# A change to a kernel

A Trainium2 kernel in raw Bass. Each change is traced through the code before it is run; then its result is given, and at the end why.

## The inputs

From the reference program:

~~~python
D_MODEL = 1024
BATCH = 1
SEQ = 512
DEPTH = 2
DEC_BATCH = 8
DEC_SEQ = 1
PAST_LEN = 512
PAGE_SIZE = 128
N_MIXERS = 2
N_HEADS = 16
HEAD_DIM = D_MODEL // N_HEADS
D_FF = 2816
CONV_WIDTH = 31
D_PLE = 256
Q_BLOCK = 128
RMS_EPS = 1e-6
LN_EPS = 1e-5
LOGIT_BIAS_INIT = -7.0
N_ATTN_LAYERS = (DEPTH + 1) // 2
N_CONV_LAYERS = DEPTH // 2
kernel_name = "stickbreaking_conformer_macaron_step"
~~~

The reference program's inputs, by name, type and shape:

~~~text
x_prompt: float32 [1, 512, 1024]
x_sample: float32 [8, 1, 1024]
cache_k: float32 [1, 40, 128, 16, 64]
cache_v: float32 [1, 40, 128, 16, 64]
state_conv: float32 [1, 8, 30, 1024]
page_table: int32 [8, 4]
p_prompt: float32 [2, 1, 512, 256]
p_sample: float32 [2, 8, 1, 256]
norm_ffn1: float32 [2, 1024]
ffn1_wg: float32 [2, 1024, 2816]
ffn1_wu: float32 [2, 1024, 2816]
ffn1_wd: float32 [2, 2816, 1024]
norm_mix: float32 [2, 1024]
attn_w_qkv: float32 [1, 1024, 3072]
attn_q_norm: float32 [1, 64]
attn_k_norm: float32 [1, 64]
attn_logit_bias: float32 [1, 16]
attn_w_o: float32 [1, 1024, 1024]
conv_w_in: float32 [1, 1024, 2048]
conv_w_dw: float32 [1, 31, 1024]
conv_b_dw: float32 [1, 1024]
conv_ln_g: float32 [1, 1024]
conv_ln_b: float32 [1, 1024]
conv_w_out: float32 [1, 1024, 1024]
norm_ffn2: float32 [2, 1024]
ffn2_wg: float32 [2, 1024, 2816]
ffn2_wu: float32 [2, 1024, 2816]
ffn2_wd: float32 [2, 2816, 1024]
norm_ple: float32 [2, 1024]
ple_w_gate: float32 [2, 1024, 1024]
ple_w_proj: float32 [2, 256, 1024]
~~~

## The kernel

This version passes the check below. Parts that the changes do not touch are left out, as marked.

~~~python
from contextlib import ExitStack
import concourse.bass as bass
from concourse import mybir
F32 = mybir.dt.float32
F32R = mybir.dt.float32r
BF16 = mybir.dt.bfloat16
I32 = mybir.dt.int32
ACT = mybir.ActivationFunctionType
ALU = mybir.AluOpType
AX = mybir.AxisListType
ds = bass.ds
P = 128
D = 1024
KD = D // P
# ... lines 15 to 19 left out
NS = 8
# ... lines 21 to 24 left out
NP = KD
PG = 4
UNITS = 5
TAPS = 31
PAD = TAPS - 1
# ... lines 30 to 42 left out
def build(nc, io):
    ctx = ExitStack()
    with ctx:
        def sb(name, shape, dt=F32):
            return ctx.enter_context(nc.sbuf_tensor(name, shape, dt))
        def sem(name):
            return ctx.enter_context(nc.semaphore(name))
# ... lines 50 to 90 left out
        (o_hi, o_lo, k_f, sg_p, sg_m, a_t, kc, vc, zs, runs, aw) = phase_memory(
            ("o_hi", [P, KD, T], F32R), ("o_lo", [P, KD, T], F32R), ("k_f", [P, T], F32),
            ("sg_p", [P, UNITS, TP], F32), ("sg_m", [P, 4, TP], F32), ("a_t", [P, 2, 4, 3, P], F32),
            ("kc", [P, PG, D], F32), ("vc", [P, PG, D], F32),
            ("zs", [P, 2, PG, NH], F32), ("runs", [P, PG, NH], F32), ("aw", [P, 2, PG, Q], F32))
        q_all, = phase_memory(("q_all", [P, KD, T], F32))
        conv_kept = (("g_last", [P, KD, PAD + NS], F32), ("y", [P, KD, T], F32), ("cv_tok", [PAD + NS, D], F32))
        g_last, y, cv_tok, mean_4, g_pad, g4, diag4, own_a, own_b, st_rows, st = phase_memory(
            *conv_kept, ("mean_4", [P, T], F32), ("g_pad", [P, 2, PAD + TP], F32), ("g4", [P, 2, 4, GW], F32), ("diag4", [P, KD, 4, GROUPS, Q], F32),
            ("own_a", [P, 2, TP], F32), ("own_b", [P, 2, TP], F32),
            ("st_rows", [4 * PAD, 2, D], F32), ("st", [P, KD, NS, PAD], F32))
# ... lines 102 to 111 left out
        q_bc = p_tok[:, :, :].rearrange("p n f -> p (n f)")
# ... lines 113 to 117 left out
        g_rows = nc.dram_tensor("g_rows", (2, P, PAD + TP), F32, kind="Internal").ap()
# ... lines 119 to 201 left out
        def load_slab(sp, n, j, src, kt):
            sp.wait_ge(slab_lo, n - 1)
            dst = w_raw[:, j, 0:kt * P].rearrange("p (k c) -> p k c", k=kt)
            sp.dma_start(dst, src).then_inc(slab_in[j], 16)
# ... lines 206 to 232 left out
        def x_post_dve(dve, at_, layer, which, m):
            dve.wait_ge(h_hi_ok, at_["xt"] + m + 1)
            dve.scalar_tensor_tensor(h_lo[:, ds(m, 1), :].rearrange("p a t -> p (a t)"),
                                     x[:, ds(m, 1), :].rearrange("p a t -> p (a t)"), gain_col(layer, which, m),
                                     h_hi[:, ds(m, 1), :].rearrange("p a t -> p (a t)").bitcast(F32),
                                     ALU.mult, ALU.subtract).then_inc(h_lo_ok, 1)
# ... lines 239 to 259 left out
        def scaled(dve, out, s, n):
            dve.wait_ge(slab_used, n + 1)
            dve.tensor_tensor(halves(out), slot(s), halves(rms[:, :]), ALU.mult).then_inc(evac, 1)
        def add_to_x(dve, s, n, m, factor):
            dve.wait_ge(slab_used, n + 1)
            xm = x[:, ds(m, 1), :].rearrange("p a (b n) -> p (a b) n", b=2)
            dve.scalar_tensor_tensor(xm, slot(s), factor, xm, ALU.mult, ALU.add).then_inc(evac, 1)
        def slab_src(w, m, k0=0, kt=KD):
            return w.rearrange("(k p) f -> p k f", p=P)[:, k0:k0 + kt, ds(m * P, P)]
        def up_sp(sp, a, layer, wg, wu):
            n0 = a["slab"]
            with sp.Fori(1 if n0 == 0 else 0, KF) as f:
                for j, w in ((0, wg), (1, wu)):
                    load_slab(sp, n0 + 2 * f + j, j, slab_src(w[layer], f), KD)
# ... lines 274 to 280 left out
        def hidden_dve(dve, a, f):
            dve.wait_ge(act_fn, a["fn"] + f + 1)
            dve.wait_ge(evac, a["tile"] + 2 * f + 2)
            dve.tensor_tensor(s_prod[:, :], s_act[:, :], s_up[:, :], ALU.mult).then_inc(prod_ok, 1)
# ... lines 285 to 288 left out
        def up_act(act, a, prev):
            n0 = a["slab"]
            for j in range(2) if prev else ():
                if n0:
                    split_hi(act, n0 + j, n0 // 2, j)
                elif j:
# ... lines 295 to 348 left out
        def to_x_sp(sp, a, spt, w, loaded=0):
            n0 = a["slab"]
            with sp.Fori(loaded // 2, KD * spt // 2) as step:
                m = 2 // spt * step
                for j in range(2):
                    src = slab_src(w, m, j * KH, KH) if spt == 2 else slab_src(w, m + j)
                    load_slab(sp, n0 + spt * m + j, j, src, KH if spt == 2 else KD)
# ... lines 356 to 419 left out
        def load_sp(sp):
# ... lines 421 to 430 left out
            for j, w in ((0, io["ffn1_wg"]), (1, io["ffn1_wu"])):
                sp.dma_start(w_raw[:, j, 0:KD * P].rearrange("p (k c) -> p k c", k=KD),
                             slab_src(w[0], 0)).then_inc(slab_in[j], 16)
# ... lines 434 to 495 left out
        def load_dve(dve):
# ... lines 497 to 511 left out
            dve.tensor_scalar(minus_bias[:, :], ps[:, 2, 1, 0:NH], -1.0, None, ALU.mult).then_inc(vec_ok, 1)
            dve.tensor_scalar(qk_gain[:, 0:1], qk_gain[:, 0:1], HD ** -0.5, None, ALU.mult).then_inc(vec_ok, 1)
# ... lines 514 to 558 left out
        k_cache_in = [sem(f"k_cache_in{g}") for g in range(PG)]
# ... lines 560 to 568 left out
        q_bc_in = sem("q_bc_in")
# ... lines 570 to 575 left out
        kq_ok = sem("kq_ok")
# ... lines 577 to 588 left out
        zw_ok = sem("zw_ok")
# ... lines 590 to 594 left out
        sv_ok = sem("sv_ok")
# ... lines 596 to 620 left out
        def attn_sp(sp):
            n0 = M["slab"]
            def kv(hp, c):
                load_slab(sp, n0 + NP + 2 * hp + c, c, qkv_src(1 + c, hp), KD)
            def page_of(cache, dst, done, b, g):
                page = sp.value_load(pages[0:1, b * PG + g:b * PG + g + 1], min_val=0, max_val=cache.shape[1] - 1)
                rows = cache[0].rearrange("n p h d -> n p (h d)")[ds(page, 1), :, :]
                sp.dma_start(dst[:, g, :], rows.rearrange("a p f -> p (a f)")).then_inc(done[g], 16)
            def k_page(b, g):
                page_of(io["cache_k"], kc, k_cache_in, b, g)
            def v_page(b, g):
                page_of(io["cache_v"], vc, v_cache_in, b, g)
            def q_spread(b):
                sp.dma_start(q_bc, q_rows[b:b + 1, :].broadcast_to([P, D])).then_inc(q_bc_in, 16)
            for m in range(NP):
                load_slab(sp, n0 + m, m % 2, qkv_src(0, m), KD)
            sp.wait_ge(first_in[3], 16)
            sp.wait_ge(slab_used, n0)
            for g in range(PG):
                k_page(0, g)
            for g in range(PG):
                v_page(0, g)
            for hp in range(2):
                for c in range(2):
                    kv(hp, c)
            for c in range(2):
                sp.wait_ge(qt_ok, c + 1)
                sp.dma_start(q_rows[:, c * TP:(c + 1) * TP], q_row[c]).then_inc(q_rows_in, 16)
            sp.wait_ge(q_rows_in, 32)
            q_spread(0)
            def next_keys(b):
                sp.wait_ge(kp_ok, kp_count(b - 1, PG - 1))
                if b > 1:
                    sp.wait_ge(kq_ok, PG * b - kp_count(b - 1, PG - 1))
                q_spread(b)
# ... lines 656 to 666 stand in the diff
                        v_page(hp - 1, g)
                if hp + 2 < NP:
                    kv(hp + 2, 1)
                elif hp + 2 == NP:
# ... lines 671 to 676 stand in the diff
                    for g in range(PG):
                        sp.wait_ge(zs_ok, 5 * (NS - 1) + g + 1)
                        page_of(io["cache_v"], kc, k_cache_in, NS - 1, g)
        def attn_pe(pe):
            n0, t0 = M["slab"], M["tile"]
            def part(n, j, s, kts, wait_k=None):
                return products(pe, slot(s), j, 0, kts, h_hi, h_lo, 0, kts[0] == 0, kts[-1] == KD - 1, wait_k)
            def whole(n, j, wait_k=None):
                pe.wait_ge(slab_lo, n + 1)
                pe.wait_ge(evac, t0 - n0 + n - 1)
                part(n, j, j, range(KD), wait_k).then_inc(slab_used, 1)
            def head_sums(m, c, s):
                pe.wait_ge(sq_qk, m + 1)
                for b in range(2):
                    ins = pe.matmul(ps[:, s, b, 0:HALF], head_ones[:, :], square[:, c, b * HALF:(b + 1) * HALF],
                                    start=True, stop=True)
                ins.then_inc(head_mm, 1)
            whole(n0, 0, lambda k: pe.wait_ge(h_lo_ok, M["xt"] - KD + k + 1))
            pe.wait_ge(evac, t0)
            stat_pe(pe, M)
            whole(n0 + 1, 1)
            head_sums(0, 0, 2)
            whole(n0 + 2, 0)
            pe.wait_ge(rms_ok, M["norm"] + 1)
            head_sums(1, 1, 3)
            whole(n0 + 3, 1)
            pe.wait_ge(head_log, 1)
            head_sums(2, 0, 2)
            with pe.Fori(2, NP // 2) as half:
                for j in range(2):
                    m = 2 * half + j
# ... lines 708 to 722 left out
            def k_turned(hp):
                if hp:
                    pe.wait_ge(zw_ok, 4 * hp)
# ... lines 726 to 732 left out
            def bank_free(hp, use):
# ... lines 734 to 741 left out
                elif use_ < OS:
                    pe.wait_ge(at_ok, UNITS * hp_ + use_ - TURNED + 1)
                elif use_ == OS:
# ... lines 745 to 800 left out
            def sample_values(b):
                pe.wait_ge(aw_ok, b + 1)
                pe.wait_ge(sv_ok, 2 * b)
                v = vc if b < NS - 1 else kc
                for g in range(PG):
                    if b < NS - 1:
                        pe.wait_ge(v_cache_in[g], 16 * b + 16)
                    else:
                        pe.wait_ge(k_cache_in[g], 16 * NS + 16)
                for c in range(2):
                    for g in range(PG):
                        ins = pe.matmul(sv_banks(b)[c][g * Q:(g + 1) * Q, :], aw[:, b % 2, g, :], v[:, g, c * TP:(c + 1) * TP],
                                        start=True, stop=True)
                ins.then_inc(sv_mm, 1)
            def sample_output(b):
                pe.wait_ge(sv_ok, 2 * b + 2)
# ... lines 817 to 824 left out
            def sample_sums(b):
                pe.wait_ge(zw_ok, 4 * b + 3)
                if b + 1 < NP:
                    pe.wait_ge(head_log, NP + b + 2)
                pe.matmul(cs_ps, from_here[:, :], sps[:, :, :].rearrange("p g c -> p (g c)"), start=True, stop=False)
                pe.matmul(cs_ps[:, 0:(PG - 1) * NH], ones[:, :],
                          runs[:, 0:PG - 1, :].rearrange("p g c -> p (g c)"), start=False, stop=True).then_inc(cs_mm, 1)
            def chunk(hp, c):
                s = c // 4
                n = n0 + NP + 2 * hp + 2 + s
                if c % 4 == 0:
                    pe.wait_ge(slab_lo, n + 1)
                    pe.wait_ge(evac, t0 + NP + 2 * hp + 1 + s)
                    if s:
                        pe.wait_ge(vt_ok, 2 * hp + 2)
                        if hp >= 2:
                            pe.wait_ge(sv_ok, 2 * hp - 2)
                    else:
                        pe.wait_ge(kt_ok, 2 * hp + 2)
                        if hp:
                            pe.wait_ge(zw_ok, 4 * hp)
# ... lines 846 to 851 left out
                        pe.wait_ge(o_lo_ok, hp)
                    products(pe, slot(s), s, 0, range(c % 4 * 2, min(c % 4 * 2 + 2, KD - 1)), o_hi, o_lo, 0,
                             c % 4 == 0, False, None, (0,))
            whole(n0 + NP, 0)
            pe.wait_ge(head_log, NP - 2)
            head_sums(NP - 1, 1, 3)
            whole(n0 + NP + 1, 1)
            k_sums(0)
            q_turned()
            k_turned(0)
            pe.wait_ge(const_ok, 10)
            for hp in range(NP - 1):
                scores(hp, (0, 1))
                scores(hp, (2, 3))
                v_turned(hp)
                scores_last(hp)
                chunk(hp, 0)
                chunk(hp, 1)
                if hp >= 2:
                    pe.wait_ge(vt_ok, 2 * hp + 2)
                    sample_values(hp - 2)
                chunk(hp, 2)
                chunk(hp, 3)
                turned(hp, 0)
                turned(hp, 1)
                turned(hp, 2)
                turned(hp, 3)
                chunk(hp, 4)
                k_sums(hp + 1)
                turned(hp, 4)
                chunk(hp, 5)
# ... lines 883 to 893 stand in the diff
            v_turned(hp)
            scores_last(hp)
            chunk(hp, 0)
            chunk(hp, 1)
            pe.wait_ge(vt_ok, 2 * hp + 2)
            sample_values(hp - 2)
            chunk(hp, 2)
# ... lines 901 to 918 stand in the diff
            chunk(hp, 7)
            sample_output(hp)
        def attn_out_pe(pe):
            n0, t0 = at["mixout", 0]["slab"], at["mixout", 0]["tile"]
            pe.wait_ge(o_lo_ok, NP)
            for m in range(2):
                products(pe, slot(m), m, 0, range(KD - 1, KD), o_hi, o_lo, 0, False, True, None, (0,))
            pe.wait_ge(os_lo_ok, NS)
            for m in range(2):
                products(pe, slot(m), m, 0, range(KD), o_hi, o_lo, 0, True, True, None, (1,)).then_inc(slab_used, 1)
            with pe.Fori(1, KD // 2) as half:
                for j in range(2):
                    m = 2 * half + j
                    pe.wait_ge(slab_lo, n0 + m + 1)
                    pe.wait_ge(evac, t0 + m - 1)
                    products(pe, slot(j), j, 0, range(KD), o_hi, o_lo, 0, True, True).then_inc(slab_used, 1)
        def attn_act(act, prev):
            n0, t0 = M["slab"], M["tile"]
            def squares(m, src, c, t):
                act.wait_ge(evac, t + 1)
                act.activation(square[:, c, :], src[:, :], ACT.Square).then_inc(sq_qk, 1)
            def factor(m, s, dst):
                if not isinstance(m, int) or m:
                    act.wait_ge(head_r, m)
                act.wait_ge(head_mm, m + 1)
                act.activation(halves(log_ms[:, :]), slot(s), ACT.Ln, scale=1.0 / HD, bias=eps[:, 0:1]).then_inc(head_log, 1)
                act.wait_ge(head_log, m + 1)
                act.activation(dst[:, :], log_ms[:, :], ACT.Exp, scale=-0.5).then_inc(head_r, 1)
            def q_step(m, half, j):
                split_hi(act, n0 + m, n0 // 2 + half, j)
                squares(m - 2, q_at(j), j, t0 + m - 2)
# ... lines 950 to 1026 left out
            def sample_exp(b):
                act.wait_ge(zw_ok, 4 * b + 4)
# ... lines 1029 to 1032 left out
            def sample_softplus(b):
                act.wait_ge(zs_ok, 5 * b + 5)
                if b:
                    act.wait_ge(zw_ok, 4 * b - 3)
# ... lines 1037 to 1050 left out
            def next_v(hp):
                split_hi(act, n0 + NP + 2 * hp + 3, (n0 + NP) // 2 + hp + 1, 1)
# ... lines 1053 to 1056 left out
            for hp in range(NP - 1):
# ... lines 1058 to 1063 left out
                next_v(hp)
# ... lines 1065 to 1088 left out
            next_v(hp)
# ... lines 1090 to 1102 left out
        def attn_dve(dve, prev_evac, prev_lo):
            n0, t0 = M["slab"], M["tile"]
            def normed(m, dst, src, factor, c):
                dve.wait_ge(head_r, m + 1)
                dve.scalar_tensor_tensor(dst, src[:, :], qk_gain[:, c:c + 1], factor[:, :],
                                         ALU.mult, ALU.mult).then_inc(qk_ok, 1)
# ... lines 1109 to 1111 left out
            def q_step(m, j):
                if not isinstance(m, int) or m > 4:
                    dve.wait_ge(qk_ok, m - 3)
                elif m == 4:
# ... lines 1116 to 1123 left out
                prev_lo(j)
            dve.wait_ge(rms_ok, M["norm"] + 1)
            for m in range(2, 6):
                q_step(m, m % 2)
            with dve.Fori(3, NP // 2 + 1) as half:
                for j in range(2):
                    q_step(2 * half + j, j)
            q_normed(NP - 1, 1)
            def k_evac(hp):
                dve.wait_ge(qk_ok, NP + hp)
                scaled(dve, k_raw[:, :], 0, n0 + NP + 2 * hp)
            def v_evac(hp):
                if hp:
                    dve.wait_ge(vt_mm, hp)
                scaled(dve, v_f[:, :], 1, n0 + NP + 2 * hp + 1)
            def ready(hp):
                dve.wait_ge(evac, t0 + NP + 2 * hp + 1)
                if hp:
                    dve.wait_ge(z_mm, UNITS * hp)
                    dve.wait_ge(kt_mm, hp)
                normed(NP + hp, k_f[:, :], k_raw, qk_r, 1)
            def later_product(hp, u):
                n = UNITS * hp + u
                dve.wait_ge(sm_ok, n + 1)
                for hd, i, c in UNIT[u]:
                    m = sg_m[:, n % 4, c:c + (i + 1) * P][:, ::-1]
                    ins = dve.tensor_tensor_scan(m, m, zero[:, :].broadcast_to([P, (i + 1) * P]), 1.0, ALU.mult, ALU.max)
                ins.then_inc(scan_ok, 1)
            def weights(hp, u):
                n = UNITS * hp + u
                dve.wait_ge(scan_ok, n + 1)
# ... lines 1155 to 1167 stand in the diff
                    dve.wait_ge(zw_ok, 4 * b - 4)
                dve.tensor_reduce(zs[:, b % 2, g, :], kc[:, g, :].rearrange("p (h d) -> p h d", d=HD),
                                  AX.X, ALU.add).then_inc(zs_ok, 1)
            def page_bias(b):
                z = zs[:, b % 2, :, :]
                dve.wait_ge(zs_ok, 5 * b + 4)
                dve.tensor_tensor(z, z, bias[:, :].unsqueeze(1).broadcast_to([P, PG, NH]), ALU.add).then_inc(zs_ok, 1)
            def page_sums(b):
                dve.wait_ge(ls_ok, 3 * b + 3)
                if b:
                    dve.wait_ge(cs_mm, b)
                dve.scalar_tensor_tensor(sps[:, :, :], zs[:, b % 2, :, :], 0.0, ls[:, :, :],
                                         ALU.max, ALU.add).then_inc(zw_ok, 1)
                dve.wait_ge(zw_ok, 4 * b + 1)
                dve.tensor_tensor(runs[:, 1, :], sps[:, 2, :], sps[:, 3, :], ALU.add).then_inc(zw_ok, 1)
                dve.tensor_copy(runs[:, 2, :], sps[:, 3, :])
                dve.wait_ge(zw_ok, 4 * b + 2)
                dve.tensor_tensor(runs[:, 0, :], runs[:, 1, :], sps[:, 1, :], ALU.add).then_inc(zw_ok, 1)
            def page_weights(b):
                z = zs[:, b % 2, :, :].rearrange("p g c -> p (g c)")
                dve.wait_ge(cs_mm, b + 1)
                dve.tensor_tensor(z, z, cs_ps, ALU.subtract).then_inc(zw_ok, 1)
            def sample_own(b):
                dve.wait_ge(sv_mm, b + 1)
                if b:
                    dve.wait_ge(os_mm, b)
                for c in range(2):
                    dve.tensor_tensor(own_heads[c].rearrange("p j (h d) -> p j h d", d=HD),
                                      sv_banks(b)[c].rearrange("p (j h d) -> p j h d", j=2, d=HD),
                                      head_at[:, c * KD:(c + 1) * KD].rearrange("p (j h) -> p j h", j=2).unsqueeze(
                                          3).broadcast_to([P, 2, 4, HD]),
                                      ALU.mult).then_inc(sv_ok, 1)
            def sample_lo(b):
                dve.wait_ge(os_hi_ok, b + 1)
                dve.tensor_tensor(sample_at(o_lo, b), os_at(b), sample_at(o_hi, b).bitcast(F32),
                                  ALU.subtract).then_inc(os_lo_ok, 1)
            def next_k(hp):
                split_lo(dve, n0 + NP + 2 * hp + 4, 0)
            def next_v(hp):
                split_lo(dve, n0 + NP + 2 * hp + 3, 1)
            def pair_lo(hp):
                dve.wait_ge(o_hi_ok, hp + 1)
                dve.tensor_tensor(o_lo[:, ds(hp, 1), 0:TP].rearrange("p a t -> p (a t)"), bank(hp, OUT),
                                  o_hi[:, ds(hp, 1), 0:TP].rearrange("p a t -> p (a t)").bitcast(F32),
                                  ALU.subtract).then_inc(o_lo_ok, 1)
# ... lines 1213 to 1221 stand in the diff
                later_product(hp, 2)
                weights(hp, 1)
                later_product(hp, 3)
# ... lines 1225 to 1250 stand in the diff
                    next_v(hp)
                    page_sums(hp)
                    page_weights(hp)
                    sample_own(hp - 1)
                    sample_lo(hp - 2)
                    sample_lo(hp - 1)
                    pair_lo(hp)
                    sample_own(hp)
                    sample_lo(hp)
        def attn_pool(pool):
            pool.wait_ge(slab_used, M["slab"])
            pool.memset(aw[:, :, :, :], 0.0).then_inc(aw_set, 1)
            for b in range(NS):
                if not on_gpsimd(b, PG - 1):
                    continue
                pool.wait_ge(q_bc_in, 16 * b + 16)
                if b:
                    pool.wait_ge(a_ok, UNITS * b)
                for g in range(PG):
                    if on_gpsimd(b, g):
                        pool.wait_ge(k_cache_in[g], 16 * b + 16)
                        pool.tensor_tensor(kc[:, g, :], kc[:, g, :], q_bc, ALU.mult).then_inc(kp_ok, 1)
        C = at["mix", 1]
        state_in = sem("state_in")
        state_mm = sem("state_mm")
        state_ok = sem("state_ok")
        g_ok = sem("g_ok")
        g4_in = [sem("g4_in0"), sem("g4_in1")]
        diag4_ok = sem("diag4_ok")
        diag_rows_in = sem("diag_rows_in")
        diag4_in = [sem(f"diag4_in{k}") for k in range(KD)]
        taps_mm = sem("taps_mm")
        own_ok = sem("own_ok")
        y_ok = sem("y_ok")
        sum_ok = sem("sum_ok")
        st_prod = sem("st_prod")
        ys_ok = sem("ys_ok")
        ln_mm = sem("ln_mm")
        yc_ok = sem("yc_ok")
        ysq_ok = sem("ysq_ok")
        var_ok = sem("var_ok")
        yn_ok = sem("yn_ok")
        c_fn = sem("c_fn")
        c_hi_ok = sem("c_hi_ok")
        c_lo_ok = sem("c_lo_ok")
        tail_mm = sem("tail_mm")
# ... lines 1297 to 1302 stand in the diff
            def both(k):
                for c in range(2):
                    src = io["conv_w_in"][0].rearrange("(k p) f -> p k f", p=P)[:, :, ds(c * D + k * P, P)]
                    load_slab(sp, n0 + 2 * k + c, c, src, KD)
            def diag_back(k):
                sp.dma_start(diag4[:, k, :, :, :].rearrange("p g i c -> p (g i c)"), diag_rows[k]).then_inc(diag4_in[k], 16)
            both(0)
            both(1)
            sp.wait_ge(slab_used, n0)
            sp.wait_ge(diag_rows_in, 16 * KD)
            diag_back(0)
            diag_back(1)
            sp.dma_start(st_rows[:, :, :], io["state_conv"][0].rearrange("(a b) w f -> a (b w) f", a=2).rearrange(
                "a r f -> r a f")).then_inc(state_in, 16)
# ... lines 1317 to 1327 stand in the diff
        def conv_tail_sp(sp):
            sp.wait_ge(tail_ok, 1)
            sp.dma_start(io["new_conv_prompt"][0, 0], cv_tok[0:PAD, :]).then_inc(conv_out, 16)
            sp.dma_start(io["new_conv_sample"][0, :, PAD - 1, :], cv_tok[PAD:, :]).then_inc(conv_out, 16)
        def conv_pe(pe):
            n0, t0 = C["slab"], C["tile"]
            def tile(k, c, wait_h=False):
                pe.wait_ge(slab_lo, n0 + 2 * k + c + 1)
                pe.wait_ge(evac, t0 + 2 * k + c - 1)
                wait_k = (lambda k: pe.wait_ge(h_lo_ok, C["xt"] - KD + k + 1)) if wait_h else None
                products(pe, slot(c), c, 0, range(KD), h_hi, h_lo, 0, True, True, wait_k).then_inc(slab_used, 1)
            def taps_pe(k):
                pe.wait_ge(g4_in[k % 2], 64 * (k // 2 + 1))
                pe.wait_ge(diag4_in[k], 16)
                if k < 2:
                    pe.wait_ge(state_ok, 3)
                else:
                    pe.wait_ge(y_ok, k - 1)
                for i in range(GROUPS):
                    for g in range(4):
                        ins = pe.matmul(ps[g * Q:(g + 1) * Q, 3, k % 2, :], diag4[:, k, g, i, :],
                                        g4[:, k % 2, g, 4 * i:4 * i + TP], start=i == 0, stop=i == GROUPS - 1)
                ins.then_inc(taps_mm, 1)
            def across(s, src, first=True, last=True):
                for b in range(2):
                    ins = pe.matmul(slot(s)[:, b, :], ones[:, :], src[:, b * HALF:(b + 1) * HALF], start=first, stop=last)
                if last:
                    ins.then_inc(ln_mm, 1)
            tile(0, 0, True)
            pe.wait_ge(evac, t0)
            stat_pe(pe, C)
# ... lines 1359 to 1361 left out
            R = 4 * PAD
            for s in range(2):
                if s:
                    pe.wait_ge(rms_ok, C["norm"] + 1)
                for k in range(s * 4, s * 4 + 4):
                    for a in range(2):
                        ins = pe.transpose(ps[:, 2 + s, k // 2 % 2, (k % 2) * 2 * R + a * R:(k % 2) * 2 * R + (a + 1) * R],
                                           st_rows[:, a, k * P:(k + 1) * P], ident[0:R, 0:R])
# ... lines 1370 to 1381 left out
            for k in range(KD):
                ins = pe.transpose(ps[0:PAD + NS, 0, k // 4, k % 4 * P:(k % 4 + 1) * P], g_last[:, k, :], ident[:, :])
# ... lines 1384 to 1395 left out
        def conv_out_sp(sp):
# ... lines 1397 to 1401 left out
            for m in range(4, KD):
                load_slab(sp, CO["slab"] + m, m % 2, slab_src(w, m), KD)
# ... lines 1404 to 1466 left out
        def conv_act(act, prev):
# ... lines 1468 to 1494 left out
            act.activation(cv_tok[:, :], ps[0:PAD + NS, 0, :, :].rearrange("p b t -> p (b t)"), ACT.Copy).then_inc(tail_ok, 1)
# ... lines 1496 to 1509 left out
        def conv_dve(dve, prev_evac, prev_lo):
# ... lines 1511 to 1515 left out
            dve.memset(g_pad[:, :, 0:PAD], 0.0).then_inc(state_ok, 1)
            dve.wait_ge(rms_ok, C["norm"] + 1)
            def state():
                for s in range(2):
                    dve.wait_ge(state_mm, s + 1)
                    for b in range(2):
                        ins = dve.tensor_copy(st[:, s * 4 + b * 2:s * 4 + b * 2 + 2, :, :],
                                              ps[:, 2 + s, b, 0:2 * NS * PAD].rearrange("p (k b w) -> p k b w", k=2, b=NS))
                    ins.then_inc(state_ok, 1)
            def state_sum():
                dve.wait_ge(state_ok, 3)
                dve.tensor_tensor(st[:, :, :, :], st[:, :, :, :],
                                  taps[:, 0:PAD * KD].rearrange("p (w k) -> p k w", k=KD).unsqueeze(2).broadcast_to(
                                      [P, KD, NS, PAD]), ALU.mult).then_inc(st_prod, 1)
# ... lines 1530 to 1536 left out
            def gated(k):
# ... lines 1538 to 1540 left out
                dve.tensor_tensor(g_pad[:, k % 2, PAD:PAD + TP], s_up[:, 0:TP], s_act[:, 0:TP], ALU.mult).then_inc(g_ok, 1)
                dve.tensor_tensor(g_last[:, k, :], s_up[:, TP - PAD:T], s_act[:, TP - PAD:T], ALU.mult).then_inc(g_ok, 1)
# ... lines 1543 to 1548 left out
            def own_taps(k):
                o0 = (TAPS - TAPS_PE) * k
                for i, w in enumerate(range(TAPS_PE, TAPS)):
                    acc = (own_a, own_b)[i % 2][:, k % 2, :]
                    src = g_pad[:, k % 2, w:w + TP]
                    if i < 2:
                        dve.wait_ge(g_ok, 2 * k + 1)
                        ins = dve.tensor_scalar(acc, src, tap(w, k), gains[:, 8 * KD + k:8 * KD + k + 1] if i == 0 else None,
                                                ALU.mult, *((ALU.add,) if i == 0 else ()))
                    else:
                        dve.wait_ge(own_ok, o0 + i - 1)
                        ins = dve.scalar_tensor_tensor(acc, src, tap(w, k), acc, ALU.mult, ALU.add)
                    ins.then_inc(own_ok, 1)
            def finish(k):
# ... lines 1563 to 1568 left out
                dve.scalar_tensor_tensor(y[:, k, TP:T], g_last[:, k, PAD:], tap(PAD, k), y[:, k, TP:T], ALU.mult, ALU.add)
# ... lines 1570 to 1578 left out
            for k in range(1, KD):
# ... lines 1580 to 1591 left out
                if k == 5:
                    dve.wait_ge(ln_mm, 1)
                    dve.tensor_scalar(halves(mean_4[:, :]), slot(2), 2.0 / D, None, ALU.mult).then_inc(mean_4_ok, 1)
# ... lines 1595 to 1603 left out
            dve.scalar_tensor_tensor(halves(dev[:, :]), slot(2), 1.0 / D, halves(mean_4[:, :]),
                                     ALU.mult, ALU.subtract).then_inc(off_ok, 1)
            def centred(k):
# ... lines 1607 to 1609 left out
                if k < 5:
                    yk = halves(y[:, k, :])
                    dve.scalar_tensor_tensor(yk, slot(2), 1.0 / D, yk, ALU.mult, ALU.subtract).then_inc(yc_ok, 1)
# ... lines 1613 to 1617 left out
            dve.wait_ge(ln_mm, 3)
            dve.wait_ge(off_ok, 2)
            dve.scalar_tensor_tensor(halves(s_gate[:, :]), slot(1), 1.0 / D, halves(s_act[:, :]),
                                     ALU.mult, ALU.subtract).then_inc(off_ok, 1)
            dve.tensor_scalar(halves(dev[:, :]), slot(2), 1.0 / D, None, ALU.mult).then_inc(mean_ok, 1)
            centred(3)
            centred(4)
            dve.wait_ge(var_ok, 2)
            for k in range(KD):
                dve.wait_ge(yc_ok, k + 1)
                dve.scalar_tensor_tensor(y[:, k, :], y[:, k, :], -1.0, s_up[:, :], ALU.mult, ALU.mult).then_inc(yn_ok, 1)
                if 0 < k < 4:
                    centred(k + 4)
                if k:
                    conv_lo(dve, k - 1)
            conv_lo(dve, KD - 1)
        def conv_lo(dve, k):
            dve.wait_ge(c_hi_ok, k + 1)
            dve.tensor_tensor(c_lo[:, k, :], y[:, k, :], c_hi[:, k, :].bitcast(F32), ALU.subtract).then_inc(c_lo_ok, 1)
        def conv_pool(pool):
            pass
        def diags_pool(pool):
            n0 = at["up1", 1]["slab"]
            pool.wait_ge(slab_used, n0)
            pool.wait_ge(taps_rows_in, 16)
            for j in range(4):
                pool.dma_start(tap4[j * Q:(j + 1) * Q, :, :, :].rearrange("p g k i -> p g (k i)"),
                               taps_rows.rearrange("(g c) (j r) -> j c g r", g=4, j=4)[j]).then_inc(tap4_in, 16)
            pool.tensor_tensor(ident4[:, :], ident[:, 0:Q], ident[:, Q:2 * Q], ALU.add).then_inc(ident4_ok, 1)
            for g in (2, 3):
                pool.wait_ge(ident4_ok, g - 1)
# ... lines 1649 to 1654 stand in the diff
                    pool.wait_ge(diag_rows_in, 16 * k)
                pool.tensor_tensor(diag_made[:, :, :, :], ident4[:, :].unsqueeze(1).unsqueeze(1).broadcast_to([P, 4, GROUPS, Q]),
                                   tap4[:, :, k, :].unsqueeze(3).broadcast_to([P, 4, GROUPS, Q]), ALU.mult).then_inc(diag4_ok, 1)
                pool.wait_ge(diag4_ok, k + 1)
                pool.dma_start(diag_rows[k], diag_made[:, :, :, :].rearrange("p g i c -> p (g i c)")).then_inc(diag_rows_in, 16)
        def conv_sums_pool(pool):
            def add_y(k):
                pool.wait_ge(y_ok, k + 1)
                if k == 0:
                    pool.wait_ge(stat_mm, C["norm"] + 1)
                    pool.tensor_copy(y_sum[:, :], y[:, 0, :]).then_inc(y_sum_ok, 1)
                else:
                    pool.wait_ge(y_sum_ok, k)
                    if k == 4:
                        pool.wait_ge(ln_mm, 1)
                    pool.tensor_tensor(y_sum[:, :], y_sum[:, :], y[:, k, :], ALU.add).then_inc(y_sum_ok, 1)
            def add_d(k):
                pool.wait_ge(ysq_ok, k + 1)
                if k == 0:
                    pool.wait_ge(rms_ok, C["norm"] + 1)
                    pool.tensor_copy(d_sum[:, :], square[:, 0, :]).then_inc(d_sum_ok, 1)
                else:
                    pool.wait_ge(d_sum_ok, k)
                    pool.tensor_tensor(d_sum[:, :], d_sum[:, :], square[:, k % 2, :], ALU.add).then_inc(d_sum_ok, 1)
            def shifted(k):
                pool.wait_ge(g_ok, 2 * k + 1)
                if k >= 2:
                    pool.wait_ge(taps_mm, k - 1)
                pool.dma_start(g_rows[k % 2], g_pad[:, k % 2, :]).then_inc(g_rows_in, 16)
                pool.wait_ge(g_rows_in, 16 * k + 16)
                for j in range(4):
# ... lines 1686 to 1696 left out
        def ple_sp(sp, a, layer):
# ... lines 1698 to 1702 left out
            with sp.Fori(0, KD // 2) as half:
                for j in range(2):
                    load_slab(sp, n0 + 2 + 2 * half + j, j, slab_src(io["ple_w_gate"][layer], 2 * half + j), KD)
# ... lines 1706 to 1760 left out
        def ple_act(act, a, layer, prev):
# ... lines 1762 to 1791 left out
            for m in range(KD):
# ... lines 1793 to 1801 left out
                elif m >= 4:
# ... lines 1803 to 1810 left out
        def ple_dve(dve, a, layer, prev_evac, prev_lo):
# ... lines 1812 to 1830 left out
            for m in range(KD):
# ... lines 1832 to 1838 left out
                dve.tensor_tensor(s_prod[:, :], s_act[:, :], pp[:, m, :], ALU.mult).then_inc(prod_x, 1)
                dve.wait_ge(prod_x, KD * layer + m + 1)
                dve.tensor_tensor(x[:, m, :], x[:, m, :], s_prod[:, :], ALU.add).then_inc(x_new, 1)
            if layer == 0:
                for m in range(2, KD):
                    x_post_dve(dve, a, 1, 0, m)
                split_lo(dve, n0 + 3 + KD, 1)
        def ple_pool(pool, a):
            for m in range(KD):
                x_add_pool(pool, a, m, m % 2, m == 0)
        block = ctx.enter_context(nc.Block())
        LAYERS = range(2)
        @block.sync
        def _(sp):
            load_sp(sp)
            for layer in LAYERS:
                up_sp(sp, at["up1", layer], layer, io["ffn1_wg"], io["ffn1_wu"])
                to_x_sp(sp, at["down1", layer], 2, io["ffn1_wd"][layer])
                if layer == 0:
                    attn_sp(sp)
                    to_x_sp(sp, at["mixout", 0], 1, io["attn_w_o"][0], loaded=2)
                    sp.wait_ge(kp_ok, kp_count(NS - 1, PG - 1))
                    sp.wait_ge(kq_ok, PG * NS - kp_count(NS - 1, PG - 1))
                    sp.wait_ge(k_out, 32 * NP)
                    sp.wait_ge(v_out, 32 * NP)
                    load_p(sp, 0)
                else:
                    conv_sp(sp)
                    conv_out_sp(sp)
                    conv_tail_sp(sp)
                up_sp(sp, at["up2", layer], layer, io["ffn2_wg"], io["ffn2_wu"])
                to_x_sp(sp, at["down2", layer], 2, io["ffn2_wd"][layer])
# ... lines 1871 to 1877 stand in the diff
        def _(pool):
            load_pool(pool)
            add_squares_pool(pool, L)
            for layer in LAYERS:
                if layer == 1:
                    diags_pool(pool)
                add_squares_pool(pool, at["down1", layer])
                (attn_pool, conv_pool)[layer](pool)
                if layer == 1:
                    conv_sums_pool(pool)
                add_squares_pool(pool, at["mixout", layer])
                add_squares_pool(pool, at["down2", layer])
                if layer == 0:
                    ple_pool(pool, at["ple", 0])
        after = {}
        for layer in LAYERS:
            after["up1", layer] = after_up(at["up1", layer])
            after["up2", layer] = after_up(at["up2", layer])
            after["down1", layer] = after_to_x(at["down1", layer], 2, layer, 1, 0.5)
            after["mixout", layer] = after_to_x(at["mixout", layer], 1, layer, 2, 1.0)
            after["down2", layer] = after_to_x(at["down2", layer], 2, layer, 3, 0.5)
        load_act_part, load_lo_part = after_load()
        @block.scalar
        def _(act):
            load_act(act)
            for layer in LAYERS:
                up_act(act, at["up1", layer], load_act_part(act) if layer == 0 else None)
                to_x_act(act, at["down1", layer], 2, layer, 1, after["up1", layer][0](act))
                (attn_act, conv_act)[layer](act, after["down1", layer][0](act))
                if layer == 0:
                    act.wait_ge(k_out, 32 * NP)
                    act.wait_ge(v_out, 32 * NP)
# ... lines 1910 to 1916 stand in the diff
        @block.vector
        def _(dve):
            load_dve(dve)
            for layer in LAYERS:
                up_dve(dve, at["up1", layer], nothing, load_lo_part(dve) if layer == 0 else None)
                to_x_dve(dve, at["down1", layer], 2, layer, 1, 0.5, after["up1", layer][1](dve), after["up1", layer][2](dve))
                (attn_dve, conv_dve)[layer](dve, after["down1", layer][1](dve), after["down1", layer][2](dve))
                if layer == 0:
                    to_x_dve(dve, at["mixout", 0], 1, 0, 2, 1.0, None, None)
                else:
                    conv_out_dve(dve)
                up_dve(dve, at["up2", layer], after["mixout", layer][1](dve), after["mixout", layer][2](dve))
                to_x_dve(dve, at["down2", layer], 2, layer, 3, 0.5, after["up2", layer][1](dve), after["up2", layer][2](dve))
                ple_dve(dve, at["ple", layer], layer, after["down2", layer][1](dve), after["down2", layer][2](dve))
        @block.tensor
        def _(pe):
            load_pe(pe)
            for layer in LAYERS:
                U1, U2 = at["up1", layer], at["up2", layer]
                up_pe(pe, U1)
                down_pe(pe, at["down1", layer], U1["hid"])
                (attn_pe, conv_pe)[layer](pe)
                if layer == 0:
                    attn_out_pe(pe)
                else:
                    conv_out_pe(pe)
                up_pe(pe, U2)
                down_pe(pe, at["down2", layer], U2["hid"])
                ple_pe(pe, at["ple", layer], layer)
_INS = ("x_prompt", "x_sample", "cache_k", "cache_v", "state_conv", "page_table", "p_prompt", "p_sample",
        "norm_ffn1", "ffn1_wg", "ffn1_wu", "ffn1_wd", "norm_mix", "attn_w_qkv", "attn_q_norm", "attn_k_norm",
        "attn_logit_bias", "attn_w_o", "conv_w_in", "conv_w_dw", "conv_b_dw", "conv_ln_g", "conv_ln_b",
        "conv_w_out", "norm_ffn2", "ffn2_wg", "ffn2_wu", "ffn2_wd", "norm_ple", "ple_w_gate", "ple_w_proj")
_OUTS = (("y_prompt", (1, 512, 1024)), ("y_sample", (8, 1, 1024)),
         ("new_k_prompt", (1, 1, 512, 16, 64)), ("new_v_prompt", (1, 1, 512, 16, 64)),
         ("new_k_sample", (1, 8, 1, 16, 64)), ("new_v_sample", (1, 8, 1, 16, 64)),
         ("new_conv_prompt", (1, 1, 30, 1024)), ("new_conv_sample", (1, 8, 30, 1024)))
# ... lines 1954 to 1959 left out
    arrays, io = {}, {}
# ... lines 1961 to 1963 left out
        io[name] = nc.dram_tensor(f"in_{name}", a.shape, _mybir.dt.from_np(a.dtype), kind="ExternalInput").ap()
    for name, shape in _OUTS:
        io[name] = nc.dram_tensor(f"out_{name}", shape, _mybir.dt.float32, kind="ExternalOutput").ap()
# ... lines 1967 to 1969 left out
~~~

## The check

Each version is built for the chip and then run in the instruction-level simulator with its race detector on. The run must end, and the outputs must be finite and agree with the reference within bounds. A version can fail by a data race, a semaphore race, a deadlock, NaN or inf, wrong values, a read of memory that it has not written, or a refusal by the build. The simulator fills memory that was never written with NaN and refuses most reads of bytes that still belong to an earlier tile.

## Change 1, to the kernel above

~~~diff
--- before.py
+++ after.py
@@ -656,11 +656,13 @@
                 for g in range(PG):
                     sp.wait_ge(zs_ok, 5 * (b - 1) + g + 1)
                     k_page(b, g)
+            def first_part(hp):
+                if hp < NP:
+                    kv(hp, 0)
+                elif hp == NP:
+                    load_slab(sp, n0 + 3 * NP, 0, slab_src(io["attn_w_o"][0], 0), KD)
+            first_part(2)
             for hp in range(NP):
-                if hp + 2 < NP:
-                    kv(hp + 2, 0)
-                elif hp + 2 == NP:
-                    load_slab(sp, n0 + 3 * NP, 0, slab_src(io["attn_w_o"][0], 0), KD)
                 if hp >= 2:
                     sp.wait_ge(sv_mm, hp - 1)
                     for g in range(PG):
@@ -671,6 +673,7 @@
                     load_slab(sp, n0 + 3 * NP + 1, 1, slab_src(io["attn_w_o"][0], 1), KD)
                 if hp == 0:
                     next_keys(1)
+                first_part(hp + 3)
                 if hp + 2 < NS:
                     next_keys(hp + 2)
                 elif hp + 2 == NS:
@@ -883,11 +886,14 @@
                 if hp >= 2:
                     sample_output(hp - 2)
                 output_a(hp)
-                sample_sums(hp)
+                if hp:
+                    sample_sums(hp)
                 chunk(hp, 6)
                 output_b(hp)
                 k_turned(hp + 1)
                 chunk(hp, 7)
+                if not hp:
+                    sample_sums(hp)
             hp = NP - 1
             scores(hp, (0, 1))
             scores(hp, (2, 3))
@@ -901,18 +907,18 @@
             chunk(hp, 3)
             turned(hp, 0)
             turned(hp, 1)
-            pe.wait_ge(sv_ok, 2 * hp - 2)
-            sample_sums(hp)
             turned(hp, 2)
             turned(hp, 3)
             chunk(hp, 4)
             turned(hp, 4)
-            pe.wait_ge(zw_ok, 4 * NS)
-            sample_values(hp - 1)
+            pe.wait_ge(sv_ok, 2 * hp - 2)
             sample_output(hp - 2)
             output_a(hp)
             chunk(hp, 5)
+            sample_sums(hp)
             chunk(hp, 6)
+            pe.wait_ge(zw_ok, 4 * NS)
+            sample_values(hp - 1)
             output_b(hp)
             sample_output(hp - 1)
             sample_values(hp)
@@ -1155,13 +1161,16 @@
                 dve.wait_ge(sg_ok, n + 1)
                 dve.tensor_tensor(sg_p[:, u, 0:TP - 1], sg_p[:, u, 0:TP - 1], sg_m[:, n % 4, 1:TP],
                                   ALU.mult).then_inc(a_ok, 1)
-            def page_scores(b, g):
+            def page_products(b, g):
+                dve.wait_ge(q_bc_in, 16 * b + 16)
+                dve.wait_ge(k_cache_in[g], 16 * b + 16)
+                dve.tensor_tensor(kc[:, g, :], kc[:, g, :], q_bc, ALU.mult).then_inc(kq_ok, 1)
+            def page_scores(b, g, made=False):
                 if on_gpsimd(b, g):
                     dve.wait_ge(kp_ok, kp_count(b, g))
                 else:
-                    dve.wait_ge(q_bc_in, 16 * b + 16)
-                    dve.wait_ge(k_cache_in[g], 16 * b + 16)
-                    dve.tensor_tensor(kc[:, g, :], kc[:, g, :], q_bc, ALU.mult).then_inc(kq_ok, 1)
+                    if not made:
+                        page_products(b, g)
                     dve.wait_ge(kq_ok, PG * b + g + 1 - kp_count(b, g))
                 if b >= 2:
                     dve.wait_ge(aw_ok, b - 1)
@@ -1213,9 +1222,9 @@
             k_evac(0)
             split_lo(dve, n0 + NP + 2, 0)
             ready(0)
+            v_evac(0)
             for hp in range(NP):
                 more = hp + 1 < NP
-                v_evac(hp)
                 later_product(hp, 0)
                 later_product(hp, 1)
                 weights(hp, 0)
@@ -1225,26 +1234,32 @@
                 weights(hp, 2)
                 later_product(hp, 4)
                 weights(hp, 3)
+                if more:
+                    next_v(hp)
+                    k_evac(hp + 1)
                 if hp >= 2:
                     sample_own(hp - 2)
                 weights(hp, 4)
                 if more:
-                    k_evac(hp + 1)
-                    next_v(hp)
                     next_k(hp)
                     if hp == 0:
                         for g in range(PG):
                             page_scores(0, g)
                         page_bias(0)
-                    page_scores(hp + 1, 0)
+                    page_products(hp + 1, 0)
                     ready(hp + 1)
+                    page_scores(hp + 1, 0, True)
                     page_sums(hp)
                     page_scores(hp + 1, 1)
-                    page_weights(hp)
+                    if hp:
+                        page_weights(hp)
                     if hp >= 2:
                         sample_lo(hp - 2)
                     page_scores(hp + 1, 2)
                     pair_lo(hp)
+                    v_evac(hp + 1)
+                    if not hp:
+                        page_weights(hp)
                     page_scores(hp + 1, 3)
                     page_bias(hp + 1)
                 else:
@@ -1297,6 +1312,7 @@
         tail_ok = sem("tail_ok")
         conv_out = sem("conv_out")
         early_mm = sem("early_mm")
+        state_out = sem("state_out")
         mean_ok = sem("mean_ok")
         def conv_sp(sp):
             n0 = C["slab"]
@@ -1317,11 +1333,8 @@
             both(2)
             sp.wait_ge(state_in, 16)
             for b in range(NS // 2):
-                rows = st_rows[b * PAD + 1:(b + 1) * PAD, :, :]
-                out = io["new_conv_sample"][0].rearrange("(a b) w f -> b w a f", a=2)
                 both(b + 3)
                 diag_back(b + 2)
-                sp.dma_start(out[b, 0:PAD - 1, :, :], rows).then_inc(conv_out, 16)
             both(KD - 1)
             for k in range(KD - 3, KD - 1):
                 diag_back(k + 1)
@@ -1649,6 +1662,7 @@
                 pool.tensor_tensor(ident4[:, :], ident4[:, :], ident[:, g * Q:(g + 1) * Q], ALU.add).then_inc(ident4_ok, 1)
             pool.wait_ge(ident4_ok, 3)
             pool.wait_ge(tap4_in, 64)
+            pool.dma_start(io["new_conv_sample"][0][:, 0:PAD - 1, :], io["state_conv"][0][:, 1:PAD, :]).then_inc(state_out, 16)
             for k in range(KD):
                 pool.wait_ge(slab_used, n0 + 4 * k + 4)
                 if k:
@@ -1871,7 +1885,8 @@
                 ple_sp(sp, at["ple", layer], layer)
             sp.wait_ge(k_out, 32 * NP)
             sp.wait_ge(v_out, 32 * NP)
-            sp.wait_ge(conv_out, 96)
+            sp.wait_ge(conv_out, 32)
+            sp.wait_ge(state_out, 16)
             sp.wait_ge(y_out[0], 16 * (KD // 2 + 1))
             sp.wait_ge(y_out[1], 16 * (KD // 2))
         @block.gpsimd
@@ -1910,7 +1925,7 @@
                     to_x_act(act, at["mixout", 0], 1, 0, 2, None)
                 else:
                     conv_out_act(act)
-                    act.wait_ge(conv_out, 96)
+                    act.wait_ge(conv_out, 32)
                 up_act(act, at["up2", layer], after["mixout", layer][0](act))
                 to_x_act(act, at["down2", layer], 2, layer, 3, after["up2", layer][0](act))
                 ple_act(act, at["ple", layer], layer, after["down2", layer][0](act))
~~~

### Trace

1. The diff, in order.
- SP: the channel-0 slab load moves into `first_part`. `first_part(2)` runs before the loop, and `first_part(hp + 3)` runs after the `next_keys(1)` spot and before `next_keys(hp + 2)`. Touches `w_raw`, `slab_in`, `slab_lo`.
- PE loop: `sample_sums(hp)` keeps its place for hp >= 1. For hp = 0 it goes after `chunk(hp, 7)`. Touches `cs_ps`, `cs_mm`, `zw_ok`.
- PE tail (hp = 7): `sample_sums(7)`, `sample_values(6)` and the `sv_ok` and `zw_ok` waits move later.
- DVE: `page_products` is split out of `page_scores`. Touches `kc`, `kq_ok`.
- DVE loop: `v_evac(0)` goes before the loop and `v_evac(hp + 1)` after `pair_lo(hp)`. `next_v` and `k_evac` move earlier. `page_weights(0)` moves after `v_evac(1)`.
- Conv: the sample state copy becomes one DRAM-to-DRAM DMA on Pool with a new `state_out`. The `conv_out` waits go from 96 to 32.

2. SP loads, first trips. With S = n0 + NP, where n0 is `M["slab"]`, slabs S..S+3 are loaded by the `hp in range(2)` loop. `first_part(2)` loads S+4 after `slab_lo >= S+3`.
- At hp = 0 `kv(2, 1)` loads S+5 after `slab_lo >= S+4`, which needs slab S+3 split. The DVE part of that is `next_v(0)`.
- `first_part(3)` loads S+6 after `slab_lo >= S+5`, which needs slab S+4 split. The DVE part is `next_k(0)`, and it precedes `page_scores(0, g)`.
- `next_keys(1)`, just before it, already waits on `zs_ok` from those page scores. So `first_part(3)` adds no backward dependence here.
- Slab numbers stay in order: S+4, S+5, S+6, S+7. At the end, `first_part(8)` at hp = 5 loads slab n0 + 3·NP, and `first_part(9)` and `first_part(10)` do nothing. This place closes on the numbering.

3. PE, hp = 0. Does anything between the old and new places of `sample_sums(0)` depend on its result? The new issue order is `output_a(0)`, `chunk(0, 6)`, `output_b(0)`, `k_turned(1)`, `chunk(0, 7)`, `sample_sums(0)`. `k_turned` opens with:
`if hp:` / `pe.wait_ge(zw_ok, 4 * hp)`.
Its argument is 1, so PE stops until `zw_ok >= 4`.

4. Who brings `zw_ok` to 4? Printed increments for b = 0:
- `page_sums(0)`: the `sps` write gives 1, `runs[:, 1, :]` gives 2, `runs[:, 0, :]` gives 3. The `tensor_copy` to `runs[:, 2, :]` carries no increment.
- `page_weights(0)`: the subtract on `z` gives 4.

The count of four per sample agrees with `sample_sums` waiting for `4 * b + 3`, `sample_exp` for `4 * b + 4`, and the tail wait for `4 * NS`. No left-out increment is needed to fill those thresholds, and an extra one would upset them.

5. What does `page_weights(0)` wait for? `dve.wait_ge(cs_mm, b + 1)`, so `cs_mm >= 1`. The printed increment of `cs_mm` is the second matmul of `sample_sums`. In PE order, `sample_sums(0)` is now behind `k_turned(1)`. That gives the cycle:
- PE at `k_turned(1)` waits for `zw_ok` 4.
- DVE at `page_weights(0)` waits for `cs_mm` 1.
- `cs_mm` 1 comes from `sample_sums(0)`, which PE has not reached.

Before the change `sample_sums(0)` preceded `k_turned(1)`, so PE could wait for 4 safely.

6. Could `page_sums(1)` raise `zw_ok` to 4 instead? It sits in DVE trip hp = 1, after everything in trip 0, `page_weights(0)` included. It is also behind `v_evac(1)`, now ahead of `page_weights(0)`. That calls `scaled(dve, v_f[:, :], 1, n0 + NP + 3)`, which waits for `slab_used >= n0 + NP + 4`. With n = n0 + NP + 2·hp + 2 + s, chunks 4 to 7 of hp = 0 belong to slab n0 + NP + 3, whose products end at `chunk(0, 7)`. PE issues that chunk after `k_turned(1)`. So DVE stops even earlier, at `v_evac(1)`, and a second cycle joins the first: PE needs `zw_ok` 4, and DVE needs `slab_used` from a chunk behind that wait.

7. Is DVE certain to stall there, whatever the timing? Both engines take their own waits in program order, and no other printed code increments `cs_mm` or the fourth `zw_ok`. ACT's `sample_exp(0)` waits for `zw_ok` 4 as well and so cannot help. The wait is met on the first pass through the loop.

8. The split products. `page_products(1, 0)` waits for `q_bc_in >= 32` and `k_cache_in[0] >= 32`, then writes `kc[:, 0, :]`. `page_scores(1, 0, True)` skips the product but keeps the `kq_ok` wait before the reduce. If `on_gpsimd(b, 0)` held for some b >= 1, DVE would multiply as well as Pool. The definition of `on_gpsimd` is left out, so that stays unsettled. SP issues `next_keys(1)` after `kp_ok` and `zs_ok` from sample 0, all ahead of this point on DVE, so its supply does not block.

9. `next_v(0)` and `k_evac(1)` now come before `weights(0, 4)`. `k_evac(1)` needs `slab_used >= n0 + NP + 3`, reached after `chunk(0, 3)`. PE issues that before `turned(0, 0)`, so it does not hang on the later weights. `chunk(0, 4)` waits for `slab_lo`, which `next_v(0)` feeds sooner than before. No cycle appears among these.

10. PE tail. `sample_sums(7)` waits for `zw_ok >= 31`, and DVE's last `page_sums(7)` precedes `page_weights(7)`. The wait for 32 now follows `sample_sums(7)`, so the tail keeps the order that trip 0 loses.

11. Conv. The Pool DMA reads `state_conv[:, 1:PAD]` and writes rows 0..PAD-2 of `new_conv_sample`. `conv_tail_sp` writes row PAD-1, so the regions are disjoint. `conv_out` loses 4 × 16 = 64 from 96, leaving 32, which matches the two tail DMAs. `state_out` is created before the blocks are traced, is incremented by 16 and is waited for at the end. The shapes are equal. This place closes on the counts.

12. Weighing. The deadlock at `k_turned(1)` holds on every schedule and is met in the first attention trip. The `on_gpsimd` question is only possible and comes later. Nothing printed before that trip introduces a race or a bad operand. The forecast is that the simulator stops with PE waiting on `zw_ok` for 4, DVE waiting on `slab_used` in `v_evac(1)`, and the other engines behind them.

Verdict before the run: it deadlocks (chance of passing: 3 in 100).

### Result

The version deadlocked.

~~~text
DeadlockException: Deadlock detected!
simulate(): machine quiescent with 9 timeline(s) still parked — deadlock:
  Core 0: DVE waits for PE, PE waits for DVE.
  The program has branches, so an instruction said to be still to come may never run.
  Core 0: DVE is stuck at I-4290 (TensorTensor, kernel.py:262): slab_used (Sem104) is 71 and must be >= 72. PE I-7654 (Matmult, kernel.py:221) would add 1, but comes 17 instructions after I-7637, where PE is stuck; 92 more instructions would add to it.
  Core 0: PE is stuck at I-7637 (EventSemaphore, just before kernel.py:716): zw_ok (Sem179) is 3 and must be >= 4. DVE I-4292 (TensorTensor, kernel.py:1198) would add 1, but comes 1 instruction after I-4290, where DVE is stuck; 28 more instructions would add to it.
  Core 0: PL is stuck at I-1562 (EventSemaphore, just before kernel.py:244): sq_ok (Sem108) is 16 and must be >= 17. ACT I-2921 (Activation, kernel.py:232) would add 1, but comes 397 instructions after I-2269, where ACT is stuck; 31 more instructions would add to it.
  Core 0: SP is stuck at I-330 (DMACopy, kernel.py:634): kq_ok (Sem166) is 3 and must be >= 4. DVE I-4295 (TensorTensor, kernel.py:1167) would add 1, but comes 3 instructions after I-4290, where DVE is stuck; 24 more instructions would add to it.
  Core 0: ACT is stuck at I-2269 (Activation, kernel.py:986): kt_mm (Sem160) is 1 and mus
~~~

## Trying a fix

Steps 3 to 6 found this: PE waits at `k_turned(1)` for `zw_ok` 4 (it is 3), while DVE waits in `v_evac(1)` for `slab_used` 72 (it is 71). For trip 0, `k_turned(1)` must follow `chunk(0, 7)` and `sample_sums(0)`, keeping both postponements.

~~~diff
--- before.py
+++ after.py
@@ -891,8 +891,10 @@
                 chunk(hp, 6)
                 output_b(hp)
-                k_turned(hp + 1)
+                if hp:
+                    k_turned(hp + 1)
                 chunk(hp, 7)
                 if not hp:
                     sample_sums(hp)
+                    k_turned(hp + 1)
             hp = NP - 1
             scores(hp, (0, 1))
~~~

`chunk(0, 7)` releases `v_evac(1)`, `sample_sums(0)` releases `page_weights(0)`, and only then does `k_turned(1)` need `zw_ok` 4. No semaphore count changes. Later trips have `page_weights(hp)` ahead of `v_evac(hp + 1)`, so they do not close this cycle. What remains is a hidden fault: the banks of `output_b(0)` and `cs_ps` are left out, and so is most of ACT's order. The reordered tail is also untested, but its printed waits agree. Chance of passing: 85 in 100.

The patched version passed the check.

The pass confirms that trip 0 gets through with `sample_sums(0)` and `page_weights(0)` both still late. The patch cures the fault rather than quieting the check, and every wait stays. It gives up the place of `k_turned(1)` ahead of `chunk(0, 7)`. Putting both `sample_sums(0)` and `page_weights(0)` back in their old places would also remove both cycles, but it would undo the two postponements. That the new order is safe for the banks of `output_b(0)` and `cs_ps` rests on the run, because those lines are left out. The patched version was not run on a chip.

## Why change 1 failed

The deciding rule comes from the code and the message: a wait cannot be met by an increment that depends on work behind that wait. Before the change `sample_sums(0)` stood ahead of `k_turned(1)`, and `page_weights(0)` did not have `v_evac(1)` in front of it. The semaphore waits are the kernel's own and each engine runs its own instruction stream, so a chip would hang too (not run).

The trace in hindsight. Step 6 decided it; steps 3 to 5 found the underlying `cs_mm` cycle, which the patched version lacks. Two slips. Step 8 says "`kp_ok` and `zs_ok` from sample 0, all ahead of this point on DVE". `kp_ok` is incremented by Pool's `pool.tensor_tensor`; DVE only waits for it. Step 12 says the `on_gpsimd` question "comes later" than the deadlock. For b = 1 it comes earlier: `page_products(1, 0)` is in DVE's trip 0, ahead of `v_evac(1)`.

Step 8's open question on `on_gpsimd` is settled for b = 1. SP needs `kq_ok` 4 and I-4295, a DVE product, would supply it. That product is page 3 of sample 1, so Pool's loop skips sample 1. For other samples the patched version keeps the split products and passes, so a double multiply is unlikely. Steps 10 and 11 concern code that the patched version retains.

To carry over. When a produce step on one engine or its consumer on another is moved later in a pipelined loop, list every wait it was moved past, including those inside helpers called for the next trip such as `k_turned(hp + 1)` and `v_evac(hp + 1)`, and check that none needs the moved step, either directly or through work on another engine.
